# A change to a kernel

A Trainium2 kernel in Tile. Each change is traced through the code before it is run; then its result is given, and at the end why.

## The inputs

From the reference program:

~~~python
D_MODEL = 2048
BATCH = 1
SEQ = 256
DEPTH = 1
PLE_DIM = 256
EPS = 1e-6
SSM_HEAD_DIM = 64
SSM_INNER = D_MODEL
SSM_HEADS = SSM_INNER // SSM_HEAD_DIM
SSM_GROUPS = 4
SSM_STATE = 128
SSM_CONV = 4
SSM_CHUNK = 128
SSM_HPG = SSM_HEADS // SSM_GROUPS
SSM_CONV_CH = SSM_INNER + 2 * SSM_GROUPS * SSM_STATE
ATT_HEAD_DIM = 64
ATT_HEADS = D_MODEL // ATT_HEAD_DIM
ATT_KV_HEADS = ATT_HEADS // 4
ATT_REP = ATT_HEADS // ATT_KV_HEADS
ATT_INNER = ATT_HEADS * ATT_HEAD_DIM
ATT_KV_DIM = ATT_KV_HEADS * ATT_HEAD_DIM
WINDOW = 128
ROPE_THETA = 500000.0
ROPE_DIM = ATT_HEAD_DIM // 4
MIX_WIDTH = SSM_INNER + ATT_INNER
IN_WIDTH = SSM_INNER + SSM_CONV_CH + SSM_HEADS + ATT_INNER + 2 * ATT_KV_DIM
D_FF = 256 * ((8 * D_MODEL // 3 + 255) // 256)
FFN_CONV = 3
kernel_name = 'hymba_ssd_swa_convffn_ple'
~~~

The reference program's inputs, by name, type and shape:

~~~text
x: float32 [1, 256, 2048]
p: float32 [1, 1, 256, 256]
positions: int32 [1, 256]
attn_norm_g: float32 [1, 2048]
w_in: float32 [1, 2048, 8224]
conv_w: float32 [1, 4, 3072]
conv_b: float32 [1, 3072]
dt_bias: float32 [1, 32]
a_log: float32 [1, 32]
d_skip: float32 [1, 32]
ssm_norm_g: float32 [1, 2048]
q_norm_g: float32 [1, 64]
k_norm_g: float32 [1, 64]
sinks: float32 [1, 32]
w_out: float32 [1, 4096, 2048]
ffn_norm_g: float32 [1, 2048]
w_up: float32 [1, 2048, 11264]
ffn_conv_w: float32 [1, 3, 11264]
ffn_conv_b: float32 [1, 11264]
w_down: float32 [1, 5632, 2048]
ple_norm_g: float32 [1, 2048]
w_ple_gate: float32 [1, 2048, 2048]
w_ple_proj: float32 [1, 256, 2048]
ple_post_g: float32 [1, 2048]
~~~

## The kernel

This version passes the check below. Parts that the changes do not touch are left out, as marked.

~~~python
import math
from contextlib import ExitStack
from fractions import Fraction
import numpy as np
import concourse.bass as bass
import concourse.tile as tile
from concourse import mybir
from concourse._compat import with_exitstack
F32 = mybir.dt.float32
F32R = mybir.dt.float32r
I32 = mybir.dt.int32
U16 = mybir.dt.uint16
AF = mybir.ActivationFunctionType
ALU = mybir.AluOpType
AX = mybir.AxisListType
PSUM = bass.MemoryType.PSUM
P = 128
T = 256
NB = T // P
D = 2048
KT = D // P
EPS = 1e-6
NC = 512
KG = 4
KW = 2
WB = 4
WR = 7
LINE = 512
HD = 64
ROPE = 16
HALF = ROPE // 2
THETA = 500000.0
NEG = -3.0e38
DFF = 5632
NPAIR = DFF // NC
SEGS = [2, 2, 2, 2, 2, 1]
PI = Fraction("3.14159265358979323846264338327950288419716939937510582097494459230781640628620899")
ROUND = 12582912.0
def _parts(value, *bits):
    out = []
    for n in bits:
        head = Fraction(round(value * 2**n), 2**n)
        out.append(float(head))
        value -= head
    return out + [float(np.float32(float(value)))]
def _turns(value):
    t = value / (2 * PI)
    return _parts(t - round(t), 13, 26)
@with_exitstack
def hybrid_layer(
# ... lines 51 to 53 left out
    xT,
    pT,
    pos,
    gains,
    ssm_cw,
    ffn_cw,
    rows,
    ppg,
    w_in,
    w_dt,
    w_out,
    w_up,
    w_down,
    w_pg,
    w_pe,
    out,
):
    nc = tc.nc
    V, S, G, PE = nc.vector, nc.scalar, nc.gpsimd, nc.tensor
    lead = ctx.enter_context(tc.tile_pool(name="lead", bufs=1)).tile([P, 480], F32, tag="lead", name="lead")
    wp = ctx.enter_context(tc.tile_pool(name="wp", bufs=WB))
    act = ctx.enter_context(tc.tile_pool(name="act", bufs=1))
    const = ctx.enter_context(tc.tile_pool(name="const", bufs=1))
    small = ctx.enter_context(tc.tile_pool(name="small", bufs=2))
    ps_acc = ctx.enter_context(tc.tile_pool(name="ps_acc", bufs=2, space=PSUM))
    ps_tr = ctx.enter_context(tc.tile_pool(name="ps_tr", bufs=2, space=PSUM))
    ms_ = ExitStack()
    ps_ms = ms_.enter_context(tc.tile_pool(name="ps_ms", bufs=2, space=PSUM))
    uid = [0]
    def nm(s):
        uid[0] += 1
        return f"{s}_{uid[0]}"
    sizes = {}
    def sb(pool, shape, tag, dt=F32, bufs=None):
        kw = {} if bufs is None else {"bufs": bufs}
        size = math.prod(shape[1:]) * (2 if dt in (mybir.dt.bfloat16, U16) else 4)
        tags = sizes.setdefault(pool.id, {})
        tags[tag] = max(tags.get(tag, 0), -(-size // 32) * 32 * (bufs or pool.bufs))
        return pool.tile(shape, dt, tag=tag, name=nm(tag), **kw)
    def fill(pool):
        n = -sum(sizes[pool.id].values()) % LINE
        if n:
            G.memset(sb(pool, [P, n // 4], "fill", bufs=1), 0.0)
    def acc_pair():
        return [ps_acc.tile([P, NC], F32, tag=f"acc{b}", name=nm(f"acc{b}")) for b in range(NB)]
    def tr_tile():
        return ps_tr.tile([P, NC], F32, tag="tr", name=nm("tr"))
    def ms_tile():
        return ps_ms.tile([P, NC], F32, tag="ms", name=nm("ms"))
    hp = ctx.enter_context(tc.tile_pool(name="hp", bufs=1))
    hres = [sb(hp, [P, D], f"h{b}") for b in range(NB)]
    mix = ExitStack()
    yp_ = mix.enter_context(tc.tile_pool(name="yp", bufs=3))
    xin_ = ExitStack()
    xin = xin_.enter_context(tc.tile_pool(name="xin", bufs=1))
    gn = sb(const, [P, 4 * KT], "gains")
    nc.scalar.dma_start(gn, gains)
    def load_first(k, pieces=1):
        xt = sb(xin, [P, T], "xt", bufs=6)
        nc.sync.dma_start(xt, xT[:, k, :])
        w = sb(wp, [P, KW, NC], "w", bufs=WR)
        n = KW // pieces
        for c in range(0, KW, n):
            cs = slice(c, c + n)
            nc.sync.dma_start(w[:, cs, :], w_in[cs, k // KW, :, (k % KW) * NC : (k % KW + 1) * NC].rearrange("c p n -> p c n"))
        return w, xt
    first = [load_first(0, KW), load_first(1, KW)]
    ps = ms_tile()
    one = nc.const_aps.tensor(1.0, [P, NC], mybir.dt.bfloat16)
    for _ in range(13):
        PE.matmul(ps, lhsT=one[:, :P], rhs=one, start=True, stop=True)
    ident = sb(const, [P, P], "ident")
    V.memset(ident, 1.0)
    G.affine_select(out=ident, in_=ident, compare_op=ALU.is_equal, fill=0.0, base=0, pattern=[[-1, P]], channel_multiplier=1)
    triu = sb(const, [P, P], "triu")
    sel = sb(const, [64, 32], "sel")
    V.tensor_tensor(out=sel, in0=ident[:64, :32], in1=ident[:64, 32:64], op=ALU.add)
    V.memset(triu, 1.0)
    G.affine_select(out=triu, in_=triu, compare_op=ALU.is_ge, fill=0.0, base=0, pattern=[[1, P]], channel_multiplier=-1)
    band = sb(const, [P, 2 * P], "band")
    V.memset(band, 0.0)
    G.affine_select(out=band[:, :P], in_=band[:, :P], compare_op=ALU.is_gt, fill=NEG, base=0, pattern=[[1, P]], channel_multiplier=-1)
    G.affine_select(out=band[:, P:], in_=band[:, P:], compare_op=ALU.is_ge, fill=NEG, base=0, pattern=[[-1, P]], channel_multiplier=1)
    nhalf = sb(const, [P, 16], "nhalf")
    V.memset(nhalf, -0.5)
    G.memset(lead, 0.0)
    junk = sb(const, [P, 1], "junk")
    S.copy(junk, nhalf[:, :1])
    scw = sb(const, [P, 24 * 5], "scw")
    rw = sb(const, [P, 256], "rows")
    dtb, alog, dsk, sink = (rw[:, i * 32 : (i + 1) * 32] for i in range(4))
    qg, kg_ = rw[:, 128:192], rw[:, 192:256]
    g_attn, g_ffn, g_ple, g_ssm = (gn[:, i * KT : (i + 1) * KT] for i in range(4))
    posi = sb(const, [P, NB], "posi", I32)
    def rstd(ss, n, cols, tag):
        t = sb(small, [P, cols], "rs_t")
        V.tensor_scalar(t, ss, 1.0 / n, EPS, op0=ALU.mult, op1=ALU.add)
        r = sb(small, [P, cols], tag)
        G.tensor_tensor(out=r, in0=t, in1=nhalf[:, :cols], op=ALU.pow)
        return r
    def split(src, hi, lo, scale=None):
        if scale is None:
            S.copy(hi, src)
            V.tensor_tensor(out=lo, in0=src, in1=hi.bitcast(F32), op=ALU.subtract)
        else:
            S.activation(out=hi, in_=src, func=AF.Copy, scale=scale)
            V.scalar_tensor_tensor(out=lo, in0=src, scalar=scale, in1=hi.bitcast(F32), op0=ALU.mult, op1=ALU.subtract)
    def load_w(src, kt=KW, pieces=1):
        w = sb(wp, [P, KW, NC], "w", bufs=WR)
        wh = sb(wp, [P, KW, NC], "wh", F32R)
        wl = sb(wp, [P, KW, NC], "wl", F32R)
        n = kt * NC // pieces
        w2, wh2, wl2 = (t.rearrange("p a b -> p (a b)") for t in (w, wh, wl))
        for i in range(pieces):
            s = slice(i * n, (i + 1) * n)
            nc.sync.dma_start(w2[:, s], src[:, s])
            split(w2[:, s], wh2[:, s], wl2[:, s])
        return wh, wl
    def products(acc, lhs, w, k0, kt, total, apart=False, halves=False, whole=None):
        wh, wl = w
        order = [(i, b) for i in range(kt) for b in range(NB)]
        if apart:
            order.sort(key=lambda ib: ib[1])
        if halves:
            order = order[:kt]
        for i, b in order:
            k = k0 + i
            hi, lo = lhs(k, b)
            PE.matmul(acc[b], lhsT=hi, rhs=wh[:, i, :], start=(k == 0), stop=False)
            PE.matmul(acc[b], lhsT=hi, rhs=wl[:, i, :], start=False, stop=False)
            PE.matmul(acc[b], lhsT=lo, rhs=wh[:, i, :], start=False, stop=(k == total - 1 or (b == NB - 1 and k + 1 == whole)))
        if halves:
            b = NB - 1
            for c in range(0, NC, NC // 2):
                cs = slice(c, c + NC // 2)
                for i in range(kt):
                    hi, lo = lhs(k0 + i, b)
                    for left, right in ((hi, wh), (hi, wl), (lo, wh)):
                        PE.matmul(
                            acc[b][:, cs],
                            lhsT=left,
                            rhs=right[:, i, cs],
                            start=False,
                            stop=True,
                            skip_group_check=True,
                        )
    def gemm(acc, lhs, srcs, halves=False):
        for s, src in enumerate(srcs):
            last = s == len(srcs) - 1
            total = len(srcs) * KW
            products(acc, lhs, load_w(src), s * KW, KW, total, last, last and halves, total - KW if halves else None)
    class Lhs:
        def __init__(self, pool, kt, tag):
            self.t = [
                (sb(pool, [P, KG, T], f"{tag}h{g}", F32R), sb(pool, [P, KG, T], f"{tag}l{g}", F32R))
                for g in range((kt + KG - 1) // KG)
            ]
        def part(self, k):
            h, l = self.t[k // KG]
            return h[:, k % KG, :], l[:, k % KG, :]
        def __call__(self, k, b):
            h, l = self.part(k)
            return h[:, b * P : (b + 1) * P], l[:, b * P : (b + 1) * P]
    def transpose_split(src, lhs, k0, gain=None):
        for half in range(2):
            tr = tr_tile().rearrange("p (a t) -> p a t", a=2)
            for i in range(2):
                f = half * 2 + i
                for b in range(NB):
                    PE.transpose(tr[:, i, b * P : (b + 1) * P], src[b][:, f * P : (f + 1) * P], ident)
            k = k0 + half * 2
            if gain is None:
                h, l = lhs.t[k // KG]
                j = k % KG
                split(tr, h[:, j : j + 2, :], l[:, j : j + 2, :])
            else:
                for i in range(2):
                    h, l = lhs.part(k + i)
                    split(tr[:, i, :], h, l, gain[:, k + i : k + i + 1])
    def conv_tile(ps, dst, taps, bias):
        n = len(taps)
        S.activation(out=dst, in_=ps, func=AF.Identity, scale=taps[n - 1], bias=bias)
        for s in range(1, n):
            V.scalar_tensor_tensor(
                out=dst[:, s:], in0=ps[:, : T - s], scalar=taps[n - 1 - s], in1=dst[:, s:], op0=ALU.mult, op1=ALU.add
            )
    def conv_chunk(src, dst, cw, ntap, c0):
        for half in range(2):
            tr = tr_tile().rearrange("p (a t) -> p a t", a=2)
            for i in range(2):
                f = half * 2 + i
                for b in range(NB):
                    PE.transpose(tr[:, i, b * P : (b + 1) * P], src[b][:, f * P : (f + 1) * P], ident)
            for i in range(2):
                f = half * 2 + i
                w = cw[:, (c0 + f) * (ntap + 1) : (c0 + f + 1) * (ntap + 1)]
                conv_tile(tr[:, i, :], dst[:, f, :], [w[:, j : j + 1] for j in range(ntap)], w[:, ntap : ntap + 1])
    def bc(a, n):
        return a.unsqueeze(2).to_broadcast([P, a.shape[1], n])
    def v3(a, m):
        return a.rearrange("p (a b) -> p a b", a=m)
    aT = Lhs(act, KT, "a")
    ssx = sb(small, [P, NB], "ssx", bufs=1)
    rx = sb(const, [P, NB], "rx")
    dtT = sb(small, [64, T], "hsq")
    acc_b, acc_c = acc_pair(), acc_pair()
    with xin_:
# ... lines 261 to 263 left out
        def first_products(k, c):
            wh, wl = parts[k]
            acc = (acc_b, acc_c)[c]
            for part, wt in enumerate((wh, wh, wl)):
                for b in range(NB):
                    PE.matmul(acc[b], lhsT=aT(k, b)[part % 2], rhs=wt[:, c, :], start=(k == 0 and not part), stop=(k == KT - 1 and part == 2))
        dt_ps = ms_tile()
        def dt_products(k):
            hi, lo = aT.part(k)
            PE.matmul(dt_ps[:64, :T], lhsT=dhl[:, k, :], rhs=hi, start=(k == 0), stop=False, skip_group_check=True)
            PE.matmul(dt_ps[:32, :T], lhsT=dhl[:, k, :32], rhs=lo, start=False, stop=(k == KT - 1), skip_group_check=True)
        by_hand = ExitStack()
        by_hand.enter_context(tc.manual_schedule(engines={PE.engine}))
        for k in range(KT):
# ... lines 278 to 284 left out
            wh = sb(wp, [P, KW, NC], "wh", F32R)
            wl = sb(wp, [P, KW, NC], "wl", F32R)
# ... lines 287 to 304 left out
            if k in (11, 12, 13):
                for i in range(4 * k - 44, 4 * k - 40):
                    dt_products(i)
        for c in range(KW):
            for k in (KT - 2, KT - 1):
                first_products(k, c)
        for k in range(KT - 4, KT):
            dt_products(k)
        by_hand.close()
        rx_ = rstd(ssx, D, NB, "rx_")
        V.tensor_copy(rx, rx_)
    def in_chunk(c):
        acc = acc_pair()
        gemm(acc, aT, [w_in[c, g] for g in range(KT // KW)])
        return acc
    def evac_scaled(acc, pool, tag, bufs=None):
        res = []
        for b in range(NB):
            t = sb(pool, [P, NC], f"{tag}{b}", bufs=bufs)
            S.activation(out=t, in_=acc[b], func=AF.Copy, scale=rx[:, b : b + 1])
            res.append(t)
        return res
    def add_to_h(acc, n):
        for b in range(NB):
            hs = hres[b][:, n * NC : (n + 1) * NC]
            V.tensor_tensor(out=hs, in0=hs, in1=acc[b], op=ALU.add)
    def next_lhs(lhs, ss, n, gain):
        for b in range(NB):
            sq = sb(small, [P, NC], "hsq")
            S.activation(out=sq, in_=hres[b][:, n * NC : (n + 1) * NC], func=AF.Square, accum_out=ss[:, b, n : n + 1])
        transpose_split([hres[b][:, n * NC : (n + 1) * NC] for b in range(NB)], lhs, 4 * n, gain)
    def finish_rstd(ss, tag):
        s1 = sb(small, [P, NB], "s1")
        V.tensor_reduce(out=s1, in_=ss, axis=AX.X, op=ALU.add)
        return rstd(s1, D, NB, tag)
    def project(lhs, w, i0, ni, after=None):
        for n in range(4):
            acc = acc_pair()
            gemm(acc, lhs, [w[i, n] for i in range(i0 * KG // KW, (i0 + ni) * KG // KW)])
            add_to_h(acc, n)
            if after:
                after(n)
    held = {}
    with tc.tile_pool(name="ssd", bufs=1) as sp, tc.tile_pool(name="dram", bufs=1, space=bass.MemoryType.DRAM) as dp:
        BT = sb(sp, [P, 4, T], "BT")
        CT = sb(sp, [P, 4, T], "CT")
        for c, (acc, dst, tag) in enumerate(((acc_b, BT, "ct"), (acc_c, CT, "Xd"))):
            t = evac_scaled(acc, sp, tag, 1)
            if c == 0:
                S.copy(dtT, dt_ps[:64, :T])
            conv_chunk(t, dst, scw, 4, 16 + 4 * c)
            S.activation(out=dst, in_=dst, func=AF.Silu)
        tr = tr_tile()
        for b in range(NB):
            PE.matmul(tr[:, b * 32 : (b + 1) * 32], lhsT=dtT[:, b * P : (b + 1) * P], rhs=sel, start=True, stop=True)
        u = sb(sp, [P, 4, NB, 8], "dt_u")
        for b in range(NB):
# ... lines 362 to 369 left out
        V.scalar_tensor_tensor(out=e, in0=u, scalar=-1.0, in1=u, op0=ALU.mult, op1=ALU.min)
        S.activation(out=e, in_=e, func=AF.Exp)
        V.tensor_scalar_add(e1, e, 1.0)
        S.activation(out=l1, in_=e1, func=AF.Ln)
        V.scalar_tensor_tensor(out=e, in0=e1, scalar=-1.0, in1=e, op0=ALU.add, op1=ALU.subtract)
        V.reciprocal(e1, e1)
        V.tensor_tensor(out=e, in0=e, in1=e1, op=ALU.mult)
        V.scalar_tensor_tensor(out=dt, in0=u, scalar=0.0, in1=l1, op0=ALU.max, op1=ALU.add)
        V.tensor_tensor(out=dt, in0=dt, in1=e, op=ALU.subtract)
        dt4 = dt.rearrange("p (g c h) -> p g c h", g=4, c=NB)
        ea = sb(sp, [P, 32], "ea")
        S.activation(out=ea, in_=alog, func=AF.Exp)
# ... lines 382 to 395 left out
        scr = dp.tile([64, P], F32, tag="scr", name="scr")
        nc.sync.dma_start(scr, acsT)
        eacs = sb(sp, [P, 64], "eacs")
        S.activation(out=eacs, in_=acs, func=AF.Exp)
# ... lines 400 to 403 left out
                seg = sb(sp, [P, 8, P], "seg", bufs=3)
# ... lines 405 to 466 left out
        def ssd_gate(g):
            acc = in_chunk(3 + 2 * g)
            zs = []
            for b in range(NB):
                z = sb(sp, [P, NC], f"z{b}")
                S.activation(out=z, in_=acc[b], func=AF.Silu, scale=rx[:, b : b + 1])
                zs.append(z)
            return zs
# ... lines 475 to 487 left out
        with tc.tile_pool(name="rope", bufs=1) as rp:
# ... lines 489 to 494 left out
            n1, n2, kk, turn, mid, low = (sb(rp, [P, NB, HALF], t) for t in ("n1", "n2", "kk", "turn", "mid", "low"))
            def nearest(dst, src, scale):
                V.tensor_scalar(dst, src, scale, ROUND, op0=ALU.mult, op1=ALU.add)
                V.tensor_scalar_sub(dst, dst, ROUND)
            def add(dst, src, c):
                V.scalar_tensor_tensor(out=dst, in0=src, scalar=c, in1=dst, op0=ALU.mult, op1=ALU.add)
            per_turn = 1.0 / (2.0 * math.pi)
# ... lines 502 to 532 left out
            V.tensor_scalar(ang, ang, 3.1415925, -3.1415925, op0=ALU.min, op1=ALU.max)
            sin_t = sb(const, [P, NB, HALF], "sin")
            S.activation(out=sin_t, in_=ang, func=AF.Sin)
            V.scalar_tensor_tensor(out=kk, in0=ang, scalar=-1.0, in1=ang, op0=ALU.mult, op1=ALU.min)
            V.tensor_scalar_add(kk, kk, math.pi / 2)
            cos_t = sb(const, [P, NB, HALF], "cos")
            S.activation(out=cos_t, in_=kk, func=AF.Sin)
        fill(const)
        for g in range(4):
            held[g] = ssd_end(g, y, zs)
            if g < 3:
                y = ssd_x(g + 1)
                zs = ssd_gate(g + 1)
            if g < 1:
                project(*held.pop(g))
    ms_.close()
    hT = Lhs(act, KT, "a")
    ssh = sb(small, [P, NB, 4], "ssh", bufs=1)
    with tc.tile_pool(name="att_s", bufs=2) as as_, tc.tile_pool(name="att", bufs=2, reuse_waits="tile") as ap_, tc.tile_pool(name="ps_sc", bufs=1, space=PSUM) as ps_sc:
        qscaled = sb(as_, [P, HD], "qgs", bufs=1)
        V.tensor_scalar_mul(qscaled, qg, HD**-0.5)
        nsink = sb(as_, [P, 32], "nsink", bufs=1)
        V.tensor_scalar_mul(nsink, sink, -1.0)
        def tables(first, second, tag):
            own, other = (sb(as_, [P, NB, ROPE], f"{tag}{i}", bufs=1) for i in range(2))
            for hs, gain in ((slice(0, HALF), first), (slice(HALF, ROPE), second)):
                for t, table in ((own, cos_t), (other, sin_t)):
                    if gain is None:
                        V.tensor_copy(t[:, :, hs], table)
                    else:
                        V.tensor_tensor(out=t[:, :, hs], in0=table, in1=gain.unsqueeze(1).to_broadcast([P, NB, HALF]), op=ALU.mult)
            V.tensor_scalar_mul(other[:, :, HALF:], other[:, :, HALF:], -1.0)
            return own, other
        qrope = tables(qscaled[:, :HALF], qscaled[:, HALF:ROPE], "qr")
        krope = tables(None, None, "kr")
        kgain = sb(as_, [P, HD], "kgs", bufs=1)
        V.tensor_copy(kgain[:, :ROPE], kg_[:, :ROPE])
        V.tensor_tensor(out=kgain[:, ROPE:], in0=kg_[:, ROPE:], in1=qscaled[:, ROPE:], op=ALU.mult)
        def norm_rope(acc, b, rope, gain=None):
            r = sb(ap_, [P, NC], "qkr")
            S.activation(out=r, in_=acc[b], func=AF.Copy, scale=rx[:, b : b + 1])
            n = sb(small, [P, NC], "hsq")
            S.activation(out=n, in_=r, func=AF.Square)
            ss = sb(as_, [P, 8], "ss8")
# ... lines 577 to 588 left out
            return r
        def flipped(dst, n, put):
            half = sb(ap_, [P, 2, n], "half", U16)
            put(half)
            flip = sb(ap_, [P, 2 * n // P, P], "flip", U16)
            nc.sync.dma_start_transpose(flip, half.rearrange("p a n -> p (a n)"))
            G.tensor_copy(dst.bitcast(U16).rearrange("p c (t a) -> p c t a", a=2), flip.rearrange("p (a c) t -> p c t a", a=2))
        def halves(t):
            return t.bitcast(U16).rearrange("p (n a) -> p a n", a=2)
        qTs = {}
        def queries(j, acc):
            qTs[j] = []
            for b in range(NB):
                n = norm_rope(acc, b, qrope)
                qT = sb(ap_, [P, 4, P], f"qT{b}")
                flipped(qT, NC, lambda half: G.tensor_copy(half, halves(n)))
                qTs[j].append(qT)
        kT = sb(ap_, [P, 8, T], "kT", bufs=1)
        def keys(acc):
            for b in range(NB):
                n = norm_rope(acc, b, krope, kgain)
                def twice(half):
                    h5 = half.rearrange("p a (h e d) -> p a h e d", h=8, e=2)
                    for e in range(2):
                        G.tensor_copy(h5[:, :, :, e, :], halves(n).rearrange("p a (h d) -> p a h d", h=8))
                flipped(kT[:, :, b * P : (b + 1) * P], 2 * NC, twice)
        v = []
        def load_v(acc):
            for b in range(NB):
                t = sb(ap_, [P, NC], f"v{b}", bufs=1)
                S.activation(out=t, in_=acc[b], func=AF.Copy, scale=rx[:, b : b + 1])
                v.append(t)
        probs = {}
        def scores(j, b, kvs):
            W = (b + 1) * P
            m = 2 * len(kvs)
            qT = qTs[j][b]
            s = sb(ap_, [P, 2 * m, W], f"s{b}", bufs=2 + b)
            sc = ps_sc.tile([P, 2, 2 * NC // (2 * W), W], F32, tag="sc", name=nm("sc"))
            for kv in kvs:
                for i in range(2):
                    for e in range(2):
                        es = slice(e * HD, (e + 1) * HD)
                        PE.matmul(
                            sc[:, e, (kv - kvs[0]) * 2 + i, :], lhsT=qT[es, kv * 2 + i, :], rhs=kT[es, 2 * j + kv, :W], start=True, stop=True
                        )
            sc = sc.rearrange("p e m w -> p (e m) w")
            V.tensor_tensor(out=s, in0=sc, in1=band[:, 2 * P - W :].unsqueeze(1).to_broadcast([P, 2 * m, W]), op=ALU.add)
            h0 = j * 8 + kvs[0] * 4
            def pairs(a):
                return a[:, h0 : h0 + 2 * m].rearrange("p (m e) -> p e m", e=2)
            nm_ = sb(as_, [P, 2 * m], "nm")
            V.tensor_reduce(out=nm_, in_=s, axis=AX.X, op=ALU.max, negate=True)
            V.tensor_tensor(out=v3(nm_, 2), in0=v3(nm_, 2), in1=pairs(nsink), op=ALU.min)
            den = sb(as_, [P, 2 * m], "den")
            for h in range(2 * m):
                S.activation(out=s[:, h, :], in_=s[:, h, :], func=AF.Exp, bias=nm_[:, h : h + 1], accum_out=den[:, h : h + 1])
            es_ = sb(as_, [P, 2 * m], "es")
            V.tensor_tensor(out=v3(es_, 2), in0=v3(nm_, 2), in1=pairs(sink), op=ALU.add)
            S.activation(out=es_, in_=es_, func=AF.Exp)
            V.tensor_tensor(out=den, in0=den, in1=es_, op=ALU.add)
            V.reciprocal(den, den)
            if b:
                for h in range(2 * m):
                    S.activation(out=s[:, h, :], in_=s[:, h, :], func=AF.Copy, scale=den[:, h : h + 1])
            else:
                V.tensor_tensor(out=s, in0=s, in1=bc(den, W), op=ALU.mult)
            p = s.rearrange("p h w -> p (h w)")
            flipped(p.rearrange("p (c t) -> p c t", t=P), 2 * m * W, lambda half: S.copy(half, halves(p)))
            for kv in kvs:
                probs[j, b, kv] = [s[:, e * m + (kv - kvs[0]) * 2 :, :][:, :2].rearrange("p h (k t) -> p h k t", t=P) for e in range(2)]
        def values(j):
            yT = Lhs(yp_, KG, "y")
            for b in range(NB):
                o = tr_tile()
                for kv in range(2):
                    pT = probs.pop((j, b, kv))
                    vs = slice((2 * j + kv) * HD, (2 * j + kv + 1) * HD)
                    for kb in range(b + 1):
                        for e in range(2):
                            PE.matmul(
                                v3(o[e * HD : (e + 1) * HD, kv * 2 * P : (kv + 1) * 2 * P], 2),
                                lhsT=v[kb][:, vs],
                                rhs=pT[e][:, :, kb, :],
                                start=(kb == 0),
                                stop=(kb == b),
                                skip_group_check=True,
                            )
                hi, lo = (t[:, :, b * P : (b + 1) * P] for t in yT.t[0])
                split(v3(o, 4), hi, lo)
            held[4 + j] = (yT, w_out, 4 + j, 1)
        def chunk(c, then):
            acc = acc_pair()
            n = KT // KW
            for s in range(n):
                products(acc, aT, load_w(w_in[c, s]), s * KW, KW, KT, s == n - 1)
                if s == n - 1:
                    then(acc)
                yield
        def output(i):
            lhs, w, i0, ni = held.pop(i)
            for n in range(4):
                acc = acc_pair()
                for s in range(2):
                    products(acc, lhs, load_w(w[i0 * 2 + s, n]), s * KW, KW, KG, s == 1)
                    if s == 1:
                        add_to_h(acc, n)
                    yield
        at = {}
        for j, first, value in ((0, (28, 31, 34), 48), (1, (43, 46, 50), 64), (2, (58, 61, 65), 79), (3, (75, 77, 80), 93)):
            for n, (b, kvs) in zip(first, ((0, (0, 1)), (1, (0,)), (1, (1,)))):
                at[n] = lambda j=j, b=b, kvs=kvs: scores(j, b, kvs)
            at[value] = lambda j=j: values(j)
        for n in range(3):
            at[98 + 2 * n] = lambda n=n: next_lhs(hT, ssh, n, g_ffn)
        def q(j):
            return chunk(12 + j, lambda acc: queries(j, acc))
        slot = 0
        with tc.manual_schedule(engines={PE.engine}):
            for part in (
                lambda: chunk(10, keys),
                lambda: q(0),
                lambda: chunk(11, load_v),
                lambda: q(1),
                lambda: output(1),
                lambda: q(2),
                lambda: output(2),
                lambda: q(3),
                *(lambda i=i: output(i) for i in range(3, 8)),
            ):
                for _ in part():
                    if slot in at:
                        at[slot]()
                    slot += 1
        fill(as_)
        next_lhs(hT, ssh, 3, g_ffn)
    rh = finish_rstd(ssh, "rh")
    mix.close()
    pp = ctx.enter_context(tc.tile_pool(name="pe", bufs=1))
    pe = [sb(pp, [P, D], f"pe{b}") for b in range(NB)]
    fcw = sb(pp, [P, 88 * 4], "fcw")
    nc.scalar.dma_start(fcw, ffn_cw)
    fill(pp)
    ph = sb(pp, [P, 2, T], "ph", F32R)
    pl = sb(pp, [P, 2, T], "pl", F32R)
    ssp = sb(small, [P, NB, 4], "ssp", bufs=1)
    pt_ = v3(pe[0][:, : 2 * T], 2)
    nc.scalar.dma_start(pt_, pT)
    split(pt_, ph, pl)
    def embed():
        def plhs(k, b):
            return ph[:, k, b * P : (b + 1) * P], pl[:, k, b * P : (b + 1) * P]
        for n in range(4):
            acc = acc_pair()
            gemm(acc, plhs, [w_pe[n, g] for g in range(2 // KW)])
            for b in range(NB):
                pc = pe[b][:, n * NC : (n + 1) * NC]
                V.tensor_copy(pc, acc[b])
                sq = sb(small, [P, NC], "hsq")
                S.activation(out=sq, in_=pc, func=AF.Square, accum_out=ssp[:, b, n : n + 1])
    with tc.tile_pool(name="ffn", bufs=2) as fp:
        def up(c):
            acc = acc_pair()
            gemm(acc, hT, [w_up[c, g] for g in range(KT // KW)])
            uc = sb(fp, [P, 4, T], "uc", bufs=1)
            for b in range(NB):
                u_ = sb(fp, [P, NC], f"u{b}", bufs=1)
                S.activation(out=u_, in_=acc[b], func=AF.Copy, scale=rh[:, b : b + 1])
                half = sb(fp, [P, 2 * NC], f"half{b}", U16, 1)
                G.tensor_copy(half.rearrange("p (a n) -> p a n", a=2), u_.bitcast(U16).rearrange("p (n a) -> p a n", a=2))
                flip = sb(fp, [P, 8, P], f"flip{b}", U16, 1)
                nc.sync.dma_start_transpose(flip, half)
                G.tensor_copy(
                    uc[:, :, b * P : (b + 1) * P].bitcast(U16).rearrange("p f (t a) -> p f t a", a=2),
                    flip.rearrange("p (a f) t -> p f t a", a=2),
                )
            cv = sb(fp, [P, 4, T], f"cv{c // NPAIR}", bufs=2 - c // NPAIR)
            for f in range(4):
                w = fcw[:, (4 * c + f) * 4 : (4 * c + f + 1) * 4]
                conv_tile(uc[:, f, :], cv[:, f, :], [w[:, j : j + 1] for j in range(3)], w[:, 3:4])
            return cv
        pair = 0
        pending = []
        ssg = sb(small, [P, NB, 4], "ssg", bufs=1)
        for s, np_ in enumerate(SEGS):
            gT = Lhs(fp, KG * np_, "g")
            for i in range(np_):
                cg = up(pair + i)
                S.activation(out=cg, in_=cg, func=AF.Silu)
                cu = up(NPAIR + pair + i)
                G.tensor_tensor(out=cg, in0=cg, in1=cu, op=ALU.mult)
                split(cg, gT.t[i][0], gT.t[i][1])
            if pending:
                project(*pending.pop())
            pending.append((gT, w_down, pair, np_))
            pair += np_
        h2T = Lhs(act, KT, "a")
        project(*pending.pop(), lambda n: next_lhs(h2T, ssg, n, g_ple))
        embed()
    rg = finish_rstd(ssg, "rg")
    with tc.tile_pool(name="ple", bufs=2) as lp:
        pgt = sb(lp, [P, D], "ppg", bufs=1)
        nc.sync.dma_start(pgt, ppg.partition_broadcast(P))
        rp_ = finish_rstd(ssp, "rp")
        for b in range(NB):
            V.scalar_tensor_tensor(out=pe[b], in0=pe[b], scalar=rp_[:, b : b + 1], in1=pgt, op0=ALU.mult, op1=ALU.mult)
        for n in range(4):
            acc = acc_pair()
            gemm(acc, h2T, [w_pg[n, g] for g in range(KT // KW)], n == 3)
            step = NC if n < 3 else NC // 2
            for b in range(NB):
                for c in range(0, NC, step):
                    ns = slice(n * NC + c, n * NC + c + step)
                    sg = sb(lp, [P, step], f"sg{step}", bufs=4)
                    S.activation(out=sg, in_=acc[b][:, c : c + step], func=AF.Sigmoid, scale=rg[:, b : b + 1])
                    V.tensor_tensor(out=sg, in0=sg, in1=pe[b][:, ns], op=ALU.mult)
                    V.tensor_tensor(out=sg, in0=sg, in1=hres[b][:, ns], op=ALU.add)
                    nc.sync.dma_start(out[b][:, ns], sg)
    fill(small)
def _cols(w, c0, n=NC):
    k = w.shape[0]
    return w[:, c0 : c0 + n].reshape(k // (KW * P), KW, P, n).transpose(0, 2, 1, 3).reshape(k // (KW * P), P, KW * n)
def _layout(a):
    o = {}
    x = a["x"].reshape(T, D)
    o["x"] = x.reshape(NB, P, D)
    o["xT"] = x.T.reshape(KT, P, T).transpose(1, 0, 2)
    o["pT"] = a["p"].reshape(T, 256).T.reshape(2, P, T).transpose(1, 0, 2)
    o["pos"] = a["positions"].reshape(NB, P).T
    def feat(v):
        return v.reshape(-1, P).T
    o["gains"] = np.concatenate([feat(a[k].reshape(-1)) for k in ("attn_norm_g", "ffn_norm_g", "ple_norm_g", "ssm_norm_g")], axis=1)
    def taps(w, b):
        wb = np.concatenate([w[0], b], axis=0)
        return wb.T.reshape(-1, P, wb.shape[0]).transpose(1, 0, 2).reshape(P, -1)
    o["ssm_cw"] = taps(a["conv_w"], a["conv_b"])
    o["ffn_cw"] = taps(a["ffn_conv_w"], a["ffn_conv_b"])
    o["rows"] = np.concatenate([a[k].reshape(-1) for k in ("dt_bias", "a_log", "d_skip", "sinks", "q_norm_g", "k_norm_g")])
    o["ppg"] = a["ple_post_g"].reshape(-1)
    w = a["w_in"][0]
    z0, x0, b0, c0, d0, q0 = 0, 2048, 4096, 4608, 5120, 5152
    k0, v0 = q0 + 2048, q0 + 2560
    order = [b0, c0]
    for g in range(4):
        order += [x0 + g * NC, z0 + g * NC]
# ... lines 834 to 847 left out
def kernel(**inputs):
# ... lines 849 to 853 left out
    for name, a in laid.items():
        arrays[f"in_{name}_dram"] = a
        args[name] = nc.dram_tensor(f"in_{name}_dram", a.shape, mybir.dt.from_np(a.dtype), kind="ExternalInput").ap()
    args["out"] = nc.dram_tensor("out_0_dram", (NB, P, D), F32, kind="ExternalOutput").ap()
# ... lines 858 to 862 left out
~~~

## The check

Each version is built for the chip and then run in the instruction-level simulator with its race detector on. The run must end, and the outputs must be finite and agree with the reference within bounds. A version can fail by a data race, a semaphore race, a deadlock, NaN or inf, wrong values, a read of memory that it has not written, or a refusal by the build. The simulator fills memory that was never written with NaN and refuses most reads of bytes that still belong to an earlier tile. Tile gives a tile its slot at its first write; tiles of one tag take their slots in the order in which the code first writes them, while other ready work may be reordered; a deadlock over slots is found when the kernel is built.

## Change 1, to the kernel above

~~~diff
--- before.py
+++ after.py
@@ -75,8 +75,9 @@
     act = ctx.enter_context(tc.tile_pool(name="act", bufs=1))
     const = ctx.enter_context(tc.tile_pool(name="const", bufs=1))
     small = ctx.enter_context(tc.tile_pool(name="small", bufs=2))
-    ps_acc = ctx.enter_context(tc.tile_pool(name="ps_acc", bufs=2, space=PSUM))
-    ps_tr = ctx.enter_context(tc.tile_pool(name="ps_tr", bufs=2, space=PSUM))
+    mixer = ExitStack()
+    ps_acc = mixer.enter_context(tc.tile_pool(name="ps_acc", bufs=2, space=PSUM))
+    ps_tr = mixer.enter_context(tc.tile_pool(name="ps_tr", bufs=2, space=PSUM))
     ms_ = ExitStack()
     ps_ms = ms_.enter_context(tc.tile_pool(name="ps_ms", bufs=2, space=PSUM))
     uid = [0]
@@ -94,15 +95,23 @@
         n = -sum(sizes[pool.id].values()) % LINE
         if n:
             G.memset(sb(pool, [P, n // 4], "fill", bufs=1), 0.0)
+    banks = []
+    def bank():
+        return banks[0].tile([P, NC], F32, tag="b", name=nm("b"))
     def acc_pair():
+        if banks:
+            return [bank() for b in range(NB)]
         return [ps_acc.tile([P, NC], F32, tag=f"acc{b}", name=nm(f"acc{b}")) for b in range(NB)]
     def tr_tile():
+        if banks:
+            return bank()
         return ps_tr.tile([P, NC], F32, tag="tr", name=nm("tr"))
     def ms_tile():
         return ps_ms.tile([P, NC], F32, tag="ms", name=nm("ms"))
     hp = ctx.enter_context(tc.tile_pool(name="hp", bufs=1))
     hres = [sb(hp, [P, D], f"h{b}") for b in range(NB)]
     mix = ExitStack()
+    mc = mix.enter_context(tc.tile_pool(name="mc", bufs=1))
     yp_ = mix.enter_context(tc.tile_pool(name="yp", bufs=3))
     xin_ = ExitStack()
     xin = xin_.enter_context(tc.tile_pool(name="xin", bufs=1))
@@ -125,12 +134,12 @@
     ident = sb(const, [P, P], "ident")
     V.memset(ident, 1.0)
     G.affine_select(out=ident, in_=ident, compare_op=ALU.is_equal, fill=0.0, base=0, pattern=[[-1, P]], channel_multiplier=1)
-    triu = sb(const, [P, P], "triu")
-    sel = sb(const, [64, 32], "sel")
+    triu = sb(mc, [P, P], "triu")
+    sel = sb(mc, [64, 32], "sel")
     V.tensor_tensor(out=sel, in0=ident[:64, :32], in1=ident[:64, 32:64], op=ALU.add)
     V.memset(triu, 1.0)
     G.affine_select(out=triu, in_=triu, compare_op=ALU.is_ge, fill=0.0, base=0, pattern=[[1, P]], channel_multiplier=-1)
-    band = sb(const, [P, 2 * P], "band")
+    band = sb(mc, [P, 2 * P], "band")
     V.memset(band, 0.0)
     G.affine_select(out=band[:, :P], in_=band[:, :P], compare_op=ALU.is_gt, fill=NEG, base=0, pattern=[[1, P]], channel_multiplier=-1)
     G.affine_select(out=band[:, P:], in_=band[:, P:], compare_op=ALU.is_ge, fill=NEG, base=0, pattern=[[-1, P]], channel_multiplier=1)
@@ -139,12 +148,13 @@
     G.memset(lead, 0.0)
     junk = sb(const, [P, 1], "junk")
     S.copy(junk, nhalf[:, :1])
-    scw = sb(const, [P, 24 * 5], "scw")
-    rw = sb(const, [P, 256], "rows")
+    scw = sb(mc, [P, 24 * 5], "scw")
+    rw = sb(mc, [P, 256], "rows")
     dtb, alog, dsk, sink = (rw[:, i * 32 : (i + 1) * 32] for i in range(4))
     qg, kg_ = rw[:, 128:192], rw[:, 192:256]
     g_attn, g_ffn, g_ple, g_ssm = (gn[:, i * KT : (i + 1) * KT] for i in range(4))
     posi = sb(const, [P, NB], "posi", I32)
+    fill(mc)
     def rstd(ss, n, cols, tag):
         t = sb(small, [P, cols], "rs_t")
         V.tensor_scalar(t, ss, 1.0 / n, EPS, op0=ALU.mult, op1=ALU.add)
@@ -158,17 +168,17 @@
         else:
             S.activation(out=hi, in_=src, func=AF.Copy, scale=scale)
             V.scalar_tensor_tensor(out=lo, in0=src, scalar=scale, in1=hi.bitcast(F32), op0=ALU.mult, op1=ALU.subtract)
-    def load_w(src, kt=KW, pieces=1):
+    def load_raw(src):
         w = sb(wp, [P, KW, NC], "w", bufs=WR)
+        nc.sync.dma_start(w.rearrange("p a b -> p (a b)"), src)
+        return w
+    def split_w(w):
         wh = sb(wp, [P, KW, NC], "wh", F32R)
         wl = sb(wp, [P, KW, NC], "wl", F32R)
-        n = kt * NC // pieces
-        w2, wh2, wl2 = (t.rearrange("p a b -> p (a b)") for t in (w, wh, wl))
-        for i in range(pieces):
-            s = slice(i * n, (i + 1) * n)
-            nc.sync.dma_start(w2[:, s], src[:, s])
-            split(w2[:, s], wh2[:, s], wl2[:, s])
+        split(w, wh, wl)
         return wh, wl
+    def load_w(src):
+        return split_w(load_raw(src))
     def products(acc, lhs, w, k0, kt, total, apart=False, halves=False, whole=None):
         wh, wl = w
         order = [(i, b) for i in range(kt) for b in range(NB)]
@@ -197,8 +207,10 @@
                             stop=True,
                             skip_group_check=True,
                         )
-    def gemm(acc, lhs, srcs, halves=False):
+    def gemm(acc, lhs, srcs, halves=False, part=None):
         for s, src in enumerate(srcs):
+            if part is not None and s not in part:
+                continue
             last = s == len(srcs) - 1
             total = len(srcs) * KW
             products(acc, lhs, load_w(src), s * KW, KW, total, last, last and halves, total - KW if halves else None)
@@ -328,10 +340,11 @@
         for b in range(NB):
             hs = hres[b][:, n * NC : (n + 1) * NC]
             V.tensor_tensor(out=hs, in0=hs, in1=acc[b], op=ALU.add)
-    def next_lhs(lhs, ss, n, gain):
+    def squares(ss, n):
         for b in range(NB):
             sq = sb(small, [P, NC], "hsq")
             S.activation(out=sq, in_=hres[b][:, n * NC : (n + 1) * NC], func=AF.Square, accum_out=ss[:, b, n : n + 1])
+    def next_lhs(lhs, n, gain):
         transpose_split([hres[b][:, n * NC : (n + 1) * NC] for b in range(NB)], lhs, 4 * n, gain)
     def finish_rstd(ss, tag):
         s1 = sb(small, [P, NB], "s1")
@@ -546,7 +559,6 @@
             if g < 1:
                 project(*held.pop(g))
     ms_.close()
-    hT = Lhs(act, KT, "a")
     ssh = sb(small, [P, NB, 4], "ssh", bufs=1)
     with tc.tile_pool(name="att_s", bufs=2) as as_, tc.tile_pool(name="att", bufs=2, reuse_waits="tile") as ap_, tc.tile_pool(name="ps_sc", bufs=1, space=PSUM) as ps_sc:
         qscaled = sb(as_, [P, HD], "qgs", bufs=1)
@@ -700,7 +712,7 @@
                 at[n] = lambda j=j, b=b, kvs=kvs: scores(j, b, kvs)
             at[value] = lambda j=j: values(j)
         for n in range(3):
-            at[98 + 2 * n] = lambda n=n: next_lhs(hT, ssh, n, g_ffn)
+            at[98 + 2 * n] = lambda n=n: squares(ssh, n)
         def q(j):
             return chunk(12 + j, lambda acc: queries(j, acc))
         slot = 0
@@ -721,80 +733,205 @@
                         at[slot]()
                     slot += 1
         fill(as_)
-        next_lhs(hT, ssh, 3, g_ffn)
+        squares(ssh, 3)
     rh = finish_rstd(ssh, "rh")
     mix.close()
-    pp = ctx.enter_context(tc.tile_pool(name="pe", bufs=1))
-    pe = [sb(pp, [P, D], f"pe{b}") for b in range(NB)]
+    mixer.close()
+    banks.append(ctx.enter_context(tc.tile_pool(name="ps8", bufs=8, space=PSUM, reuse_waits="tile")))
+    pp = ctx.enter_context(tc.tile_pool(name="fcw", bufs=1))
     fcw = sb(pp, [P, 88 * 4], "fcw")
     nc.scalar.dma_start(fcw, ffn_cw)
     fill(pp)
-    ph = sb(pp, [P, 2, T], "ph", F32R)
-    pl = sb(pp, [P, 2, T], "pl", F32R)
-    ssp = sb(small, [P, NB, 4], "ssp", bufs=1)
-    pt_ = v3(pe[0][:, : 2 * T], 2)
-    nc.scalar.dma_start(pt_, pT)
-    split(pt_, ph, pl)
-    def embed():
-        def plhs(k, b):
-            return ph[:, k, b * P : (b + 1) * P], pl[:, k, b * P : (b + 1) * P]
-        for n in range(4):
+    scratch = ctx.enter_context(tc.tile_pool(name="pe_d", bufs=1, space=bass.MemoryType.DRAM))
+    pe_d = scratch.tile([NB, P, D], F32, tag="pe_d", name="pe_d")
+    by_hand = tc.manual_schedule(engines={PE.engine})
+    by_hand.__enter__()
+    with tc.tile_pool(name="ffn", bufs=2) as fp:
+        def staged(i):
+            return sb(fp, [P, NC], f"c{i}", bufs=1)
+        pt_ = sb(fp, [P, 4, T], "uc", bufs=1)[:, :2, :]
+        nc.scalar.dma_start(pt_, pT)
+        ph, pl = (sb(fp, [P, KG, T], f"g{e}0", F32R)[:, :2, :] for e in "hl")
+        split(pt_, ph, pl)
+        def embed(n):
             acc = acc_pair()
-            gemm(acc, plhs, [w_pe[n, g] for g in range(2 // KW)])
-            for b in range(NB):
-                pc = pe[b][:, n * NC : (n + 1) * NC]
-                V.tensor_copy(pc, acc[b])
-                sq = sb(small, [P, NC], "hsq")
-                S.activation(out=sq, in_=pc, func=AF.Square, accum_out=ssp[:, b, n : n + 1])
-    with tc.tile_pool(name="ffn", bufs=2) as fp:
-        def up(c):
-            acc = acc_pair()
-            gemm(acc, hT, [w_up[c, g] for g in range(KT // KW)])
+            gemm(acc, lambda k, b: (ph[:, k, b * P : (b + 1) * P], pl[:, k, b * P : (b + 1) * P]), [w_pe[n, 0]])
+            for b in range(NB):
+                t = staged(n % 2 * 2 + b)
+                V.tensor_copy(t, acc[b])
+                nc.scalar.dma_start(pe_d[b, :, n * NC : (n + 1) * NC], t)
+        normed = []
+        def norm(n):
+            t = sb(fp, [P, NB, NC], f"cv{n % 2}", bufs=1)
+            for b in range(NB):
+                hs = hres[b][:, n * NC : (n + 1) * NC]
+                if n:
+                    S.activation(out=t[:, b, :], in_=hs, func=AF.Copy, scale=rh[:, b : b + 1])
+                else:
+                    V.tensor_scalar_mul(t[:, b, :], hs, rh[:, b : b + 1])
+            normed.append(t)
+        mixed, plain = [], []
+        def left(n):
+            src = normed[n]
+            def flip(half):
+                tr = bank().rearrange("p (a t) -> p a t", a=2)
+                for i in range(2):
+                    f = half * 2 + i
+                    for b in range(NB):
+                        PE.transpose(tr[:, i, b * P : (b + 1) * P], src[:, b, f * P : (f + 1) * P], ident)
+                return tr
+            F = sb(fp, [P, 4, T], "uc", bufs=1).rearrange("p f (a t) -> p (f a) t", a=2)
+            tr = flip(0)
+            for i, dst in ((0, F[:, 0:8:7, :]), (1, F[:, 1:3, :])):
+                k = 4 * n + i
+                S.activation(out=dst, in_=v3(tr[:, i, :], 2), func=AF.Copy, scale=g_ffn[:, k : k + 1])
+            for o, x0, x1, op in ((3, 7, 2, ALU.add), (4, 3, 0, ALU.subtract), (5, 0, 7, ALU.subtract), (6, 1, 4, ALU.subtract)):
+                V.tensor_tensor(out=F[:, o, :], in0=F[:, x0, :], in1=F[:, x1, :], op=op)
+            hi, lo = (sb(act, [P, KG * T], f"a{e}{n}", F32R)[:, : 7 * P].rearrange("p (f t) -> p f t", f=7) for e in "hl")
+            split(F[:, :7, :], hi, lo)
+            mixed.append((hi, lo))
+            tr = flip(1)
+            h, l = (sb(fp, [P, 2, T], f"p{e}{n}", F32R, 1) for e in "hl")
+            for i in range(2):
+                k = 4 * n + 2 + i
+                split(tr[:, i, :], h[:, i, :], l[:, i, :], g_ffn[:, k : k + 1])
+            plain.append((h, l))
+        def run(acc, lhs, rhs, start, stop):
+            (hi, lo), (wh, wl) = lhs, rhs
+            PE.matmul(acc, lhsT=hi, rhs=wh, start=start, stop=False)
+            PE.matmul(acc, lhsT=hi, rhs=wl, start=False, stop=False)
+            PE.matmul(acc, lhsT=lo, rhs=wh, start=False, stop=stop)
+        P1, P6, P7, P5, Q2, Q4, Q3, Q22 = range(8)
+        A11, A12, A22, S1, S2, S3, S4 = range(7)
+        def cell_mixed(acc, q, c, first, last):
+            kp = 2 * q
+            wg, wu = (load_raw(w_up[n, kp]) for n in (c, NPAIR + c))
+            ta, tb = (sb(fp, [P, KW, NC], t, bufs=1) for t in ("ta", "tb"))
+            for o, x0, x1 in ((ta[:, 0], wu[:, 0], wg[:, 0]), (ta[:, 1], wu[:, 1], wu[:, 0]), (tb[:, 0], wu[:, 1], ta[:, 0]), (tb[:, 1], wg[:, 1], tb[:, 0])):
+                G.tensor_tensor(out=o, in0=x0, in1=x1, op=ALU.subtract)
+            g = split_w(wg)
+            v = [sb(fp, [P, NC], f"v{e}", F32R, 1) for e in "hl"]
+            split(wu[:, 1], *v)
+            a, b = split_w(ta), split_w(tb)
+            right = {P1: (g, 0), Q2: (g, 1), P5: (a, 0), P7: (a, 1), P6: (b, 0), Q4: (b, 1)}
+            hi, lo = mixed[q]
+            left_ = {P1: A11, Q2: A12, Q3: S4, P5: S1, P7: S3, P6: S2, Q4: A22}
+            order = (P1, P5, P7, P6, Q4, Q2, Q3) if first else (P1, Q2, Q3, P5, P7, P6, Q4)
+            for m in order:
+                f = left_[m]
+                if m == Q3:
+                    r = v
+                else:
+                    w, i = right[m]
+                    r = [t[:, i, :] for t in w]
+                run(acc[m], (hi[:, f, :], lo[:, f, :]), r, first, last and m in (P1, P5, P6, P7))
+        def cell_plain(acc, q, c, first, last):
+            kp = 2 * q + 1
+            h, l = plain[q]
+            for n, out_ in ((c, (Q2, Q4)), (NPAIR + c, (Q3, Q22))):
+                w = load_w(w_up[n, kp])
+                for b, m in enumerate(out_):
+                    for i in range(KW):
+                        bs = slice(b * P, (b + 1) * P)
+                        run(
+                            acc[m],
+                            (h[:, i, bs], l[:, i, bs]),
+                            [t[:, i, :] for t in w],
+                            first and m == Q22 and i == 0,
+                            last and i == KW - 1,
+                        )
+        def finish(c, us):
             uc = sb(fp, [P, 4, T], "uc", bufs=1)
             for b in range(NB):
-                u_ = sb(fp, [P, NC], f"u{b}", bufs=1)
-                S.activation(out=u_, in_=acc[b], func=AF.Copy, scale=rh[:, b : b + 1])
                 half = sb(fp, [P, 2 * NC], f"half{b}", U16, 1)
-                G.tensor_copy(half.rearrange("p (a n) -> p a n", a=2), u_.bitcast(U16).rearrange("p (n a) -> p a n", a=2))
+                G.tensor_copy(half.rearrange("p (a n) -> p a n", a=2), us[b].bitcast(U16).rearrange("p (n a) -> p a n", a=2))
                 flip = sb(fp, [P, 8, P], f"flip{b}", U16, 1)
                 nc.sync.dma_start_transpose(flip, half)
                 G.tensor_copy(
                     uc[:, :, b * P : (b + 1) * P].bitcast(U16).rearrange("p f (t a) -> p f t a", a=2),
                     flip.rearrange("p (a f) t -> p f t a", a=2),
                 )
-            cv = sb(fp, [P, 4, T], f"cv{c // NPAIR}", bufs=2 - c // NPAIR)
+            cv = sb(fp, [P, 4, T], f"cv{c // NPAIR}", bufs=1)
             for f in range(4):
                 w = fcw[:, (4 * c + f) * 4 : (4 * c + f + 1) * 4]
                 conv_tile(uc[:, f, :], cv[:, f, :], [w[:, j : j + 1] for j in range(3)], w[:, 3:4])
             return cv
+        def up(c, before=None):
+            acc = [bank() for _ in range(8)]
+            half = KT // KW // 2
+            for q in range(half):
+                if before:
+                    before(q)
+                cell_mixed(acc, q, c, q == 0, q == half - 1)
+                if q == half - 1:
+                    c0, y, x, z = (staged(i) for i in range(4))
+                    S.copy(c0, acc[P1])
+                    V.tensor_tensor(out=x, in0=c0, in1=acc[P6], op=ALU.add)
+                    V.tensor_tensor(out=y, in0=x, in1=acc[P5], op=ALU.add)
+                    V.tensor_tensor(out=x, in0=x, in1=acc[P7], op=ALU.add)
+                    V.tensor_tensor(out=z, in0=x, in1=acc[P5], op=ALU.add)
+                cell_plain(acc, q, c, q == 0, q == half - 1)
+            for t, m in ((c0, Q2), (x, Q4), (y, Q3), (z, Q22)):
+                V.tensor_tensor(out=t, in0=t, in1=acc[m], op=ALU.add)
+            cg = finish(c, (c0, x))
+            S.activation(out=cg, in_=cg, func=AF.Silu)
+            cu = finish(NPAIR + c, (y, z))
+            G.tensor_tensor(out=cg, in0=cg, in1=cu, op=ALU.mult)
+            return cg
+        def boundary(q):
+            if q == 0:
+                for n in range(3):
+                    embed(n)
+                norm(0)
+                left(0)
+                norm(1)
+                embed(3)
+                left(1)
+            elif q < 3:
+                norm(q + 1)
+                left(q + 1)
+        def down(seg, ns, after=None):
+            lhs, i0, ni = seg
+            for n in ns:
+                acc = acc_pair()
+                gemm(acc, lhs, [w_down[i, n] for i in range(i0 * KG // KW, (i0 + ni) * KG // KW)])
+                add_to_h(acc, n)
+                if after:
+                    after(n)
         pair = 0
-        pending = []
+        pending = None
         ssg = sb(small, [P, NB, 4], "ssg", bufs=1)
-        for s, np_ in enumerate(SEGS):
+        for np_ in SEGS:
             gT = Lhs(fp, KG * np_, "g")
             for i in range(np_):
-                cg = up(pair + i)
-                S.activation(out=cg, in_=cg, func=AF.Silu)
-                cu = up(NPAIR + pair + i)
-                G.tensor_tensor(out=cg, in0=cg, in1=cu, op=ALU.mult)
+                cg = up(pair + i, None if pair + i else boundary)
                 split(cg, gT.t[i][0], gT.t[i][1])
-            if pending:
-                project(*pending.pop())
-            pending.append((gT, w_down, pair, np_))
+                if pending:
+                    down(pending, range(4)[i * 4 // np_ : (i + 1) * 4 // np_])
+            pending = (gT, pair, np_)
             pair += np_
         h2T = Lhs(act, KT, "a")
-        project(*pending.pop(), lambda n: next_lhs(h2T, ssg, n, g_ple))
-        embed()
+        def after(n):
+            squares(ssg, n)
+            if n:
+                next_lhs(h2T, n - 1, g_ple)
+        down(pending, range(4), after)
     rg = finish_rstd(ssg, "rg")
     with tc.tile_pool(name="ple", bufs=2) as lp:
         pgt = sb(lp, [P, D], "ppg", bufs=1)
-        nc.sync.dma_start(pgt, ppg.partition_broadcast(P))
-        rp_ = finish_rstd(ssp, "rp")
+        nc.scalar.dma_start(pgt, ppg.partition_broadcast(P))
+        pe = [sb(lp, [P, D], f"pe{b}", bufs=1) for b in range(NB)]
+        ssp = sb(lp, [P, NB], "ssp", bufs=1)
+        for b in range(NB):
+            nc.scalar.dma_start(pe[b], pe_d[b])
+            sq = sb(lp, [P, D], "sq", bufs=1)
+            S.activation(out=sq, in_=pe[b], func=AF.Square, accum_out=ssp[:, b : b + 1])
+        rp_ = rstd(ssp, D, NB, "rp")
         for b in range(NB):
             V.scalar_tensor_tensor(out=pe[b], in0=pe[b], scalar=rp_[:, b : b + 1], in1=pgt, op0=ALU.mult, op1=ALU.mult)
-        for n in range(4):
-            acc = acc_pair()
-            gemm(acc, h2T, [w_pg[n, g] for g in range(KT // KW)], n == 3)
+        def gate(n, acc, part=None):
+            gemm(acc, h2T, [w_pg[n, g] for g in range(KT // KW)], n == 3, part)
+        def end(n, acc):
             step = NC if n < 3 else NC // 2
             for b in range(NB):
                 for c in range(0, NC, step):
@@ -804,6 +941,18 @@
                     V.tensor_tensor(out=sg, in0=sg, in1=pe[b][:, ns], op=ALU.mult)
                     V.tensor_tensor(out=sg, in0=sg, in1=hres[b][:, ns], op=ALU.add)
                     nc.sync.dma_start(out[b][:, ns], sg)
+        accs = [acc_pair() for n in range(2)]
+        gate(0, accs[0], range(6))
+        next_lhs(h2T, 3, g_ple)
+        gate(1, accs[1], range(6))
+        for n in range(2):
+            gate(n, accs[n], range(6, 8))
+            end(n, accs[n])
+        for n in range(2, 4):
+            acc = acc_pair()
+            gate(n, acc)
+            end(n, acc)
+    by_hand.__exit__(None, None, None)
     fill(small)
 def _cols(w, c0, n=NC):
     k = w.shape[0]
~~~

### Trace

1. The diff, in order.
 - `ps_acc` and `ps_tr` move to an ExitStack `mixer`. `bank()` hands out [P, 512] F32 tiles of one tag `b` from `banks[0]`.
 - A new SBUF pool `mc` inside `mix` takes `triu`, `sel`, `band`, `scw`, `rw`.
 - `load_w` becomes `load_raw` plus `split_w`. `gemm` gets `part`.
 - `next_lhs` loses its squares to `squares(ss, n)`. `hT` goes.
 - After attention, `mixer.close()` is followed by a PSUM pool `ps8` with `bufs=8`. `pe` goes to a DRAM tile `pe_d`. PE is scheduled by hand to the end.
 - The up projection becomes a seven-product 2x2 scheme: `left`, `cell_mixed`, `cell_plain`, with eight accumulators, called from `up` with a hook `boundary`.
 - `project` is replaced by `down` there. The tail is reordered with `gate` and `end`.

2. Pool moves. `mc` opens after `hp` and before `yp` and `xin`, so `mix.close()` pops `yp`, then `mc`. The last printed readers of `band`, `sink` and `kg_` are in the attention block, which precedes `mix.close()`. `hp`, opened on `ctx` after the PSUM pools, is SBUF; PSUM pools nest separately, and `ms_` is already closed when `mixer.close()` runs. Closed.

3. PSUM size. Before: `acc0` x2, `acc1` x2, `tr` x2, `ms` x2, eight banks. After `ms_`, `ps_sc` and `mixer` close, `ps8` takes 8 x 2 KiB = 16 KiB per partition. The Trainium skill gives 8 banks of 2 KiB per partition, so this fits exactly and leaves no ninth bank.

4. Algebra of `left`. `F` has 8 blocks of 128. For i=0, `F[:, 0:8:7, :]` is blocks 0 and 7, so A11 and A21. For i=1, blocks 1 and 2 are A12 and A22. Then F3 = F7+F2 = A21+A22 = S1, F4 = S1-A11 = S2, F5 = A11-A21 = S3, F6 = A12-S2 = S4. This matches `A11, A12, A22, S1, S2, S3, S4 = range(7)`. All eight blocks read are written first.

5. Algebra of the right side. B11=wg0, B21=wg1, B12=wu0, B22=wu1. `ta[:,0]` = B12-B11, `ta[:,1]` = B22-B12, `tb[:,0]` = B22-ta0, `tb[:,1]` = B21-tb0, which is minus the usual T4. Since Q4 holds A22 times that, it is added at the end. Outputs: c0 = P1, then +Q2 gives block (0, gate). x = P1+P6+P7, +Q4 gives (1, gate). y = P1+P6+P5, +Q3 gives (0, up). z = x+P5, +Q22 gives (1, up). `finish(c, (c0, x))` and `finish(NPAIR + c, (y, z))` agree. The formulas are right.

6. Operands. The `G.tensor_tensor` subtractions have SBUF operands only. Each vector add out of PSUM has one PSUM input. `mixed[q]` covers k = 4q, 4q+1, and `w_up[n, 2q]` the same k; plain takes 4q+2, 4q+3 with `2q+1`. Start flags: seven accumulators start in the mixed cell of q=0, Q22 in the plain cell with `i == 0`. Each is alone in its bank. Legal.

7. SBUF in the up phase, in KiB. `ffn`: `g` four tags x 4 x 2 = 32, `cv0`, `cv1` 8, `uc` 4, `half` 4, `flip` 4, `c0..c3` 8, `ph`/`pl` 0..3 16, `ta`, `tb` 8, `vh`, `vl` 4: 88. `act` 32, `wp` 28+16+16 = 60, `hp` 16. Sum 196 KiB = 200704 bytes. `lead` 1920, `fcw` with fill 1536, printed `const` about 1536 with fill, `small` about 5 KiB: near 210900 bytes of the about 208 KiB that the Trainium skill leaves usable. It fits on the printed lines; tags in left-out lines cannot be added.

8. Weight slots. `cell_mixed` holds three `wh` and three `wl` of four while its matmuls run; `cell_plain` takes a fourth and then waits for the first to be released by matmuls already issuable. No cycle there. `ta` and `tb` wait for their own splits and for the `G.tensor_tensor` subtractions that read them.

9. Bank slots by hand for the first `up(0, boundary)`. `acc = [bank() for _ in range(8)]` makes tiles but takes no slot; slots come at first write.
 - q=0: `before(0)` runs `embed(0..2)`, `norm(0)`, `left(0)`, `norm(1)`, `embed(3)`, `left(1)`. Their banks are written, evacuated and released, since no accumulator is written yet. This part proceeds.
 - `cell_mixed(acc, 0, ...)` first writes P1, P5, P7, P6, Q4, Q2, Q3: seven slots.
 - `cell_plain(acc, 0, ...)` writes Q22 with start: the eighth slot.
 - q=1: `before(1)` takes the branch `elif q < 3`, so `norm(2)` and `left(2)`. `left(2)` calls `flip(0)`, whose `tr = bank()` is a new tile of tag `b`, first written by `PE.transpose(tr[...])`.

10. Can that ninth tile find a slot? A slot returns when all accesses of its tile are done. P1's last read is `S.copy(c0, acc[P1])` under `if q == half - 1`, that is q=3. P5, P6, P7 are read in the same block. Q2, Q4, Q3, Q22 are read after the loop in `for t, m in ((c0, Q2), ...)`. None is finished at q=1, and all eight receive matmuls in q=1, 2 and 3. So no slot frees before q=3.

11. Can the q=3 work run first? `cell_mixed(acc, 1, ...)` stands after `left(2)` in the code, and PE is under `by_hand = tc.manual_schedule(engines={PE.engine})`, so PE keeps program order: the transposes precede it. Even with reordering, `cell_mixed(acc, 2, ...)` reads `mixed[2]`, which is made from the `tr` that `left(2)` waits for, and P1 needs that product before its read. The wait is a true cycle: `tr` waits for an accumulator's release, which waits for the product of q=2, which waits for `tr`. Neither `reuse_waits="tile"` nor the lazy slot removes it, as the eight accumulators are all written before. `left(3)` at q=2 repeats the fault.

12. Remaining places. Later `up` calls pass `None`, so they make no `tr` inside. `down` after an `up` takes two banks once the Q reads release them. In the tail, `accs` holds at most four banks and `next_lhs(h2T, 3, g_ple)` takes two: at most six of eight. `gate` parts 0..5 read k up to 11, from `h2T` groups 0..2, filled by `after`. `pe_d` is written by embed's DMAs and read later through the same tile. No other fault shows.

13. Weighing. The certain fault is step 11: a ninth bank is wanted while eight accumulators are live and unfinished. It holds on every schedule and is met at slot assignment, before any value is computed. The space sum of step 7 is tight but inside. The forecast is a deadlock over PSUM slots, found when the kernel is built.

Verdict before the run: it deadlocks (chance of passing: 4 in 100).

### Result

The version deadlocked.

~~~text
DeadlockException: Deadlock detected!
Tile vh_1228_5824 (needed by I-5826, InstTensorCopy from kernel.py::166) is waiting for a slot of tag 'vh' of pool 'ffn' (bufs=1); all of that tag's slots are held by vh_1202_5711.
Tile b_1190_5671 (needed by I-5672, InstMatmult from kernel.py::781) is waiting for a slot of tag 'b' of pool 'ps8' (bufs=8); all of that tag's slots are held by b_1118_5412, b_1119_5413, b_1120_5414, b_1121_5415, b_1122_5416, b_1123_5417, b_1124_5418, b_1125_5419.
Tile wh_1212_5764 (needed by I-5766, InstTensorCopy from kernel.py::166) is waiting for a slot of tag 'wh' of pool 'wp' (bufs=4); all of that tag's slots are held by wh_1200_5707, wh_1204_5715, wh_1206_5719, wh_1209_5746.
Tile w_1256_5949 (needed by I-5950, InstDMACopy from kernel.py::173) is waiting for a slot of tag 'w' of pool 'wp' (bufs=7); all of that tag's slots are held by w_1211_5762, w_1222_5810, w_1223_5812, w_1234_5857, w_1237_5875, w_1240_5893, w_1241_5895.
Tile ta_1242_5897 (needed by I-5899, InstTensorTensor from kernel.py::811) is waiting for a slot of tag 'ta' of pool 'ffn' (bufs=1); all of that tag's slots are held by ta_1224_5814.
If the tiles on a line above must be live at the same time, raise bufs= for their tag or give some of them another tag.
  line 1007, in kernel: with tile.TileContext(nc, schedule_with_timeline_sim=True) as tc:
~~~

## Trying a fix

Steps 9 to 11 found it: b_1190_5671 is the ninth `ps8` tile, `left(2)`'s `tr` at q=1, and b_1118_5412 to b_1125_5419 are the eight accumulators. The `vh`, `wh`, `w` and `ta` lines queue behind it. Every transpose must precede the first accumulator write.

~~~diff
--- before.py
+++ after.py
@@ -888,7 +888,7 @@
                 embed(3)
                 left(1)
-            elif q < 3:
-                norm(q + 1)
-                left(q + 1)
+                for n in range(2, 4):
+                    norm(n)
+                    left(n)
         def down(seg, ns, after=None):
             lhs, i0, ni = seg
~~~

All four `left` calls now stand before P1's first write, so each `tr` is evacuated and frees its bank before the eight accumulators need theirs. No tile is added: `norm(2)` and `norm(3)` wait for `cv0` and `cv1`, released by the transposes of `left(0)` and `left(1)`, and the operands of each `left(n)` have their own tags. What remains is a fault hidden so far, in the tight SBUF total, the left-out lines or the numeric bounds. Chance of passing: 87 in 100.

The patched version passed the check.

The pass confirms that the bank cycle was the only fault the check meets. The patch, not run on a chip, cures it by putting the transposes of `left(2)` and `left(3)` ahead of the first `up`'s products instead of between them. "Every transpose must precede" is too strong: between `cell_mixed` and `cell_plain` of q=0, Q22's bank is free, and both calls could stand there, untested.

## Why change 1 failed

A PSUM slot is taken at a tile's first write and returns only when the tile's last access is done. The first half is the check's own text; the return is borne out by the message's list of holders. Before the change, transposes drew on `ps_tr`, a pool of its own with `bufs=2`, so accumulators in `ps_acc` could not hold the banks that a transpose needed.

On a chip. The build stops while the instructions are being ordered, so no program exists and nothing reaches a chip.

The trace in hindsight. The forecast was right. Step 10 decided it, and step 11 closed the cycle through `mixed[2]`. One detail of step 12 is loose: it lets `down` take its banks only after the Q reads, though the banks of P1, P5, P6 and P7 are read out before those; its conclusion stands. Step 8's weight slots do appear in the message, but as waits behind the held PE, so its "No cycle there" holds. Step 2 took it that SBUF and PSUM pools nest separately, and step 7 could not add left-out tags; the patched version passes with those allocations unchanged, which speaks for both.

To carry over. When a change keeps every slot of one tag held across loop trips, as the eight accumulators do here, list each further tile of that tag that is first written while all the slots are held. Check that some slot is released without needing that tile's result, or work that an engine kept in program order does after it.
